# A change to a kernel

A Trainium2 kernel in raw Bass. Each change is traced through the code before it is run; then its result is given, and at the end why.

## The inputs

From the reference program:

~~~python
D_MODEL = 1024
BATCH = 1
SEQ = 512
DEPTH = 1
CHUNK = 64
N_META = 16
PAD_FRONT = (-N_META) % CHUNK
CONV_DIM = D_MODEL
CONV_WIDTH = 31
M_HEADS = 4
M_DV = D_MODEL // M_HEADS
M_DK = M_DV // 2
M_DIM = M_HEADS * M_DV
QK_SCALE = M_DK ** -0.5
N_EXPERTS = 32
TOP_K = 4
D_FF = D_MODEL
SWIGLU_ALPHA = 1.702
SWIGLU_LIMIT = 7.0
MOE_BLOCK = 128
NORM_EPS = 1e-5
NEG_GATE = -1.0e4
GLU_OFF = 0
Q_OFF = GLU_OFF + 2 * CONV_DIM
K_OFF = Q_OFF + M_HEADS * M_DK
V_OFF = K_OFF + M_HEADS * M_DK
I_OFF = V_OFF + M_DIM
F_OFF = I_OFF + M_HEADS
O_OFF = F_OFF + M_HEADS
GC_OFF = O_OFF + M_DIM
GM_OFF = GC_OFF + D_MODEL
N_IN = GM_OFF + D_MODEL
kernel_name = 'hybrid_conformer_mlstm_moe_block'
_drawn_inputs = setup_inputs
def setup_inputs(seed: int = 0) -> dict:
    key = jax.random.key(seed)
    ks = jax.random.split(key, 24)
    D = D_MODEL
    nrm = jax.random.normal
    b_in = 0.02 * nrm(ks[4], (DEPTH, N_IN), jnp.float32)
    b_in = b_in.at[:, F_OFF:O_OFF].add(jnp.linspace(3.0, 6.0, M_HEADS))
    return {
        'x': nrm(ks[0], (BATCH, SEQ, D), jnp.float32),
        'meta_tokens': nrm(ks[1], (N_META, D), jnp.float32),
        'norm_mix_g': 1.0 + 0.02 * nrm(ks[2], (DEPTH, D), jnp.float32),
        'w_in': nrm(ks[3], (DEPTH, D, N_IN), jnp.float32) * D ** -0.5,
        'b_in': b_in,
        'conv_dw_w': nrm(ks[5], (DEPTH, CONV_WIDTH, CONV_DIM), jnp.float32) * CONV_WIDTH ** -0.5,
        'conv_dw_b': 0.02 * nrm(ks[6], (DEPTH, CONV_DIM), jnp.float32),
        'conv_ln_g': 1.0 + 0.02 * nrm(ks[7], (DEPTH, CONV_DIM), jnp.float32),
        'conv_ln_b': 0.02 * nrm(ks[8], (DEPTH, CONV_DIM), jnp.float32),
        'conv_pw_w': nrm(ks[9], (DEPTH, CONV_DIM, D), jnp.float32) * CONV_DIM ** -0.5,
        'conv_pw_b': 0.02 * nrm(ks[10], (DEPTH, D), jnp.float32),
        'mlstm_norm_g': 1.0 + 0.02 * nrm(ks[11], (DEPTH, M_DIM), jnp.float32),
        'mlstm_out_w': nrm(ks[12], (DEPTH, M_DIM, D), jnp.float32) * M_DIM ** -0.5,
        'w_out': nrm(ks[13], (DEPTH, D, D), jnp.float32) * D ** -0.5,
        'norm_ffn_g': 1.0 + 0.02 * nrm(ks[14], (DEPTH, D), jnp.float32),
        'router_w': nrm(ks[15], (DEPTH, D, N_EXPERTS), jnp.float32) * D ** -0.5,
        'router_b': 0.01 * nrm(ks[16], (DEPTH, N_EXPERTS), jnp.float32),
        'expert_w1': nrm(ks[17], (DEPTH, N_EXPERTS, D, 2 * D_FF), jnp.float32) * D ** -0.5,
        'expert_b1': 0.02 * nrm(ks[18], (DEPTH, N_EXPERTS, 2 * D_FF), jnp.float32),
        'expert_w2': nrm(ks[19], (DEPTH, N_EXPERTS, D_FF, D), jnp.float32) * D_FF ** -0.5,
        'expert_b2': 0.02 * nrm(ks[20], (DEPTH, N_EXPERTS, D), jnp.float32),
        'final_norm_g': 1.0 + 0.02 * nrm(ks[21], (D,), jnp.float32),
    }
def setup_inputs(seed=0):
    import zlib
    import numpy as np
    out = dict(_drawn_inputs(seed))
    spreads = {}
    factors = {'expert_b1': 5.495, 'expert_b2': 6.268, 'final_norm_g': 2.746}
    for name, (base, spread) in spreads.items():
        noise = np.random.default_rng([zlib.crc32(name.encode()), seed]).standard_normal(out[name].shape)
        drawn = base * np.exp(spread * noise) if base else spread * noise
        out[name] = jnp.asarray(drawn.astype(out[name].dtype))
    for name, factor in factors.items():
        out[name] = (out[name] * factor).astype(out[name].dtype)
    return out
~~~

## The kernel

This version passes the check below. Parts that the changes do not touch are left out, as marked.

~~~python
import concourse.bass as bass
from concourse import mybir
from contextlib import ExitStack
import numpy as np
F32 = mybir.dt.float32
F32R = mybir.dt.float32r
BF16 = mybir.dt.bfloat16
I32 = mybir.dt.int32
U32 = mybir.dt.uint32
ACT = mybir.ActivationFunctionType
ALU = mybir.AluOpType
AX = mybir.AxisListType
P = 128
D = 1024
SEQ = 512
META = 16
NT = META + SEQ
HALF = NT // 2
KT = D // P
TT = SEQ // P
HEADS = 4
DV = D // HEADS
DK = DV // 2
VW = DV + 1
CHUNKS = TT + 1
CONV_W = 31
CONV_STEPS = CONV_W + 1
# ... lines 28 to 37 left out
GRP = 256
# ... lines 39 to 49 left out
F_ROW = 32
W_ROW, FLOOR_ROW = 32, 64
ROWS = 96
GLU_PAIR, QK_PAIR, V_PAIR, SIG_PAIR, PW_PAIR, OW_PAIR, WO_PAIR = 0, 4, 6, 8, 14, 16, 18
B_A, B_Q, B_SIG, LN_G, LN_B, PW_B, MN_G, DW_B = 0, 16, 24, 48, 56, 64, 72, 80
VEC_ROWS = 88
N_VECS = 12
# ... lines 57 to 59 left out
PASSES = -(-SEQ // SLOTS)
PARTS = 3
NONE = 1 << 14
RING = 12
W1C = KT
LATE = 3
# ... lines 66 to 72 stand in the diff
                 conv_pw_w, conv_pw_b, mlstm_norm_g, mlstm_out_w, w_out, norm_ffn_g, router_w, router_b,
                 expert_w1, expert_b1, expert_w2, expert_b2, final_norm_g, out):
    ctx = ExitStack()
    with ctx:
        def sem(name):
            return ctx.enter_context(nc.semaphore(name))
# ... lines 79 to 93 left out
        u_hi, u_hi_at = take("u_hi", [P, KT, NT], F32R)
# ... lines 95 to 98 left out
        u_lo, u_lo_at = take("u_lo", [P, KT, NT], F32R)
        conv, conv_at = take("conv", [P, KT, SEQ])
        q_sb, q_at = take("q_sb", [P, HEADS, SEQ])
        k_sb, _ = take("k_sb", [P, HEADS, NT])
        v_sb, v_at = take("v_sb", [P, TT, HEADS, VW])
        v_meta, _ = take("v_meta", [META, HEADS, VW])
# ... lines 105 to 109 left out
        cols, _ = take("cols", [P, CHUNKS, ROWS])
        decay, _ = take("decay", [P, HEADS, TT])
        ident, _ = take("ident", [P, P])
        mean_w, _ = take("mean_w", [P, P])
        maskpos, _ = take("maskpos", [P, P])
        taps, _ = take("taps", [P, KT, CONV_W])
        vec, _ = take("vec", [P, VEC_ROWS])
        small, _ = take("small", [P, 64])
        assert top[0] <= limit, (top[0], limit)
        x_sb = at("x_sb", [P, TT, D], F32, gates_at)
        g_bc = at("g_bc", [P, D], F32, gates_at + chan)
        meta_sb = at("meta_sb", [META, D], F32, gates_at + chan + size([P, D]))
        square_out = at("square_out", [P, D], F32, gates_at + chan + 2 * size([P, D]))
        vec_rows = at("vec_rows", [VEC_ROWS, P], F32, conv_at)
        tap_rows = at("tap_rows", [CONV_W, D], F32, conv_at + size([P, P]))
        wif = at("wif", [P, KT, P], F32, v_at)
        wif_hi = at("wif_hi", [P, KT, P], F32R, v_at + size([P, KT, P]))
        wif_lo = at("wif_lo", [P, KT, P], F32R, v_at + 2 * size([P, KT, P]))
        rows_at, row = v_at + 3 * size([P, KT, P]), size([HEADS, NT])
        i_row = at("i_row", [HEADS, NT], F32, rows_at)
        f_row = at("f_row", [HEADS, NT], F32, rows_at + row)
        t_row = at("t_row", [HEADS, NT], F32, rows_at + 2 * row)
        keep_row = at("keep_row", [HEADS, NT], F32, q_at)
        b_row = at("b_row", [HEADS, NT], F32, q_at + row)
        e_row = at("e_row", [HEADS, NT], F32, q_at + 2 * row)
        sg = at("sg", [P, 2, HALF], F32, probs_at)
        EVEN, ODD = 6, 7
        vb_bc = at("vb_bc", [P, D], F32, probs_at + size([P, D]))
        gate_rows = at("gate_rows", [P, NT], F32, state_at)
        m_row = at("m_row", [HEADS, NT], F32, state_at + row)
        inter_row = at("inter_row", [HEADS, NT], F32, state_at + 2 * row)
        squares = at("squares", [P, KT, SEQ], F32, gates_at + 2 * chan)
        channel_sum = at("channel_sum", [P, SEQ], F32, h_tok_at + size([P, SEQ]))
# ... lines 143 to 188 left out
        earlier = in_stage("earlier", [P, P], BF16)
# ... lines 190 to 220 left out
        if_bias = small[:, 11:12]
        m_prev = small[0:HEADS, 12:17]
        minus_m_end = small[0:HEADS, 17:22]
# ... lines 224 to 227 left out
        q_bias = small[:, 38:42]
# ... lines 229 to 233 left out
        banks = ctx.enter_context(nc.psum_tensor("banks", [P, 8, 512], F32)).ap()
        x_in = [sem(f"x_in{i}") for i in range(TT)]
        meta_in, g_in, vecs_in, ifw_in, vb_in = sem("meta_in"), sem("g_in"), sem("vecs_in"), sem("ifw_in"), sem("vb_in")
        consts_made, ifw_zeroed = sem("consts_made"), sem("ifw_zeroed")
        squared, rstd_made, scaled = sem("squared"), sem("rstd_made"), sem("scaled")
        u_transposed, u_hi_made, u_lo_made = sem("u_transposed"), sem("u_hi_made"), sem("u_lo_made")
        vecs_transposed, vecs_made = sem("vecs_transposed"), sem("vecs_made")
        ifw_hi_made, ifw_lo_made, if_mm, if_rows = sem("ifw_hi_made"), sem("ifw_lo_made"), sem("if_mm"), sem("if_rows")
# ... lines 242 to 245 left out
        glu_sig = sem("glu_sig")
        glu_out = sem("glu_out")
        qk_out, v_out = sem("qk_out"), sem("v_out")
        sig_out = sem("sig_out")
        conv_step, dve_step, act_step, pool_step = sem("conv_step"), sem("dve_step"), sem("act_step"), sem("pool_step")
        abs_f, softplus, m_rows, gate_rows_made = sem("abs_f"), sem("softplus"), sem("m_rows"), sem("gate_rows_made")
        ln_mm, centered, squares_made, summed_up, var_made, rstd_bc_made = sem("ln_mm"), sem("centered"), sem("squares_made"), sem("summed_up"), sem("var_made"), sem("rstd_bc_made")
        normed, silu_made, silu_hi_made, silu_lo_made = sem("normed"), sem("silu_made"), sem("silu_hi_made"), sem("silu_lo_made")
        cols_mm, cols_made = sem("cols_mm"), sem("cols_made")
# ... lines 255 to 277 left out
        def w_source(stage_pair, s, j):
            m, a0, b0, step = {
                QK_PAIR: (w_in[0], Q_OFF, K_OFF, GRP),
                V_PAIR: (w_in[0], V_OFF, V_OFF + GRP, 2 * GRP),
                PW_PAIR: (conv_pw_w[0], 0, GRP, 2 * GRP),
                OW_PAIR: (mlstm_out_w[0], 0, GRP, 2 * GRP),
# ... lines 284 to 289 stand in the diff
        IDX = 3 + TG
        last_part = slice(NE * (PARTS - 1), NE * PARTS)
        block = ctx.enter_context(nc.Block())
        @block.sync
        def _(sp):
# ... lines 295 to 299 left out
            def load_glu(n, first=False):
                for s in range(2):
                    if not first:
                        sp.wait_ge(w_lo_made[s], n)
                    for part, off in enumerate((0, GATE_OFF)):
                        cols = win[:, :, bass.ds(n * GRP + (off + P * s), P)]
                        sp.dma_start(stage[:, s, :, P * part:P * (part + 1)], cols).then_inc(w_in_sem[s], 16)
            win = w_in[0].rearrange("(k p) n -> p k n", p=P)
            xt = x[0].rearrange("(i p) d -> i p d", p=P)
            for i in range(TT):
                sp.dma_start(x_sb[:, i], xt[i]).then_inc(x_in[i], 16)
            sp.dma_start(meta_sb, meta_tokens).then_inc(meta_in, 16)
# ... lines 312 to 316 left out
            for r, src, n in rows:
                sp.dma_start(vec_rows[r:r + n], src.rearrange("(r c) -> r c", c=P)).then_inc(vecs_in, 16)
            sp.dma_start(tap_rows, conv_dw_w[0]).then_inc(vecs_in, 16)
            with nc.allow_non_contiguous_dma(reason="8 biases"):
                for r, off in ((0, I_OFF), (F_ROW, F_OFF)):
                    sp.dma_start(if_bias[r:r + HEADS], b2[off:off + HEADS].rearrange("(r c) -> r c", c=1)).then_inc(vecs_in, 16)
# ... lines 323 to 334 left out
            def load_chunk(e, c):
                if c < W1C:
                    src = expert_w1[0, bass.ds(e, 1), P * c:P * (c + 1), :].rearrange("e p (g n) -> p (e g) n", g=2)
                    sp.dma_start(w1_ring[c], src).then_inc(ring_in[c], 16)
                else:
                    m = c - W1C
                    src = expert_w2[0, bass.ds(e, 1), 2 * P * m:2 * P * (m + 1), :].rearrange("e (k p) n -> p (e k) n", p=P)
# ... lines 342 to 402 left out
        def _(pool):
            steps = [0]
            def chain(ins):
                steps[0] += 1
                ins.then_inc(pool_step, 1)
                pool.wait_ge(pool_step, steps[0])
# ... lines 409 to 427 left out
            def rstd(rows, sums, to, n, done=None):
                chain(nc.gpsimd.tensor_scalar(to, sums, 1.0 / n, EPS, ALU.mult, ALU.add))
                ins = nc.gpsimd.tensor_tensor(to, to, minus_half[0:rows].to_broadcast([rows, to.shape[1]]), ALU.pow)
# ... lines 431 to 503 left out
            def carry_wait(i):
                nc.gpsimd.tensor_tensor(carrier[:, 1 + i:2 + i], carrier[:, 0:1], carrier[:, 0:1], ALU.add).then_inc(idx_step, 1)
# ... lines 506 to 512 left out
            with pool.Fori(0, passes) as q:
                with pool.Fori(0, NE) as e:
# ... lines 515 to 518 left out
                    for t in range(TG):
                        pool.wait_ge(y_made, n * TG + (t + 2))
                        carry_wait(1 + t)
                        pool.indirect_dma_start(out=y_dram, out_offset=bass.IndirectOffsetOnAxis(ap=row_now[:, t:t + 1], axis=0),
# ... lines 523 to 525 left out
            for i in range(TT):
                pool.wait_ge(squared, CHUNKS + TT + i + 1)
                rstd(P, f_square[:, i:i + 1], f_rstd[:, i:i + 1], D, rstd_made)
        def u2T_part(act, i):
            for f in range(2):
# ... lines 531 to 533 left out
                nc.scalar.activation(u2T[:, i % 2, 4 * f:4 * f + 4], banks[:, 4 * (1 - i % 2) + f].rearrange("p (k t) -> p k t", t=P),
                                     ACT.Copy).then_inc(u2T_made, 1)
        @block.scalar
        def _(act):
            steps = [0]
            def chain(ins):
                steps[0] += 1
                ins.then_inc(act_step, 1)
                act.wait_ge(act_step, steps[0])
            act.dma_start(g_bc, norm_mix_g.to_broadcast([P, D])).then_inc(g_in, 16)
            def split_hi(n, s):
                act.wait_ge(w_in_sem[s], w_loads(n))
                act.wait_ge(mm_done, pair_tick(n, 8 if s else 2) - PAIR_TICKS)
                nc.scalar.activation(w_hi[:, s], stage[:, s], ACT.Copy).then_inc(w_hi_made[s], 1)
            for i in range(CHUNKS):
                n = P if i < TT else META
                act.wait_ge(x_in[i] if i < TT else meta_in, 16)
                src = x_sb[:, i] if i < TT else meta_sb
                if i:
# ... lines 553 to 593 stand in the diff
                    unit = 2 * ct + h
# ... lines 595 to 616 stand in the diff
                split_hi(V_PAIR + j + 1, 0)
                split_hi(V_PAIR + j + 1, 1)
            def sigmoid_pair(j):
                n = SIG_PAIR + j
                for s in range(2):
                    for c in range(GT):
                        act.wait_ge(mm_done, pair_tick(n, (5 + 3 * c) if s else 1 + c))
                        t = 2 * s + c
                        nc.scalar.activation(gates[:, bass.ds(4 * j + t, 1), :], banks[:, 4 + c:5 + c], ACT.Sigmoid,
# ... lines 626 to 632 stand in the diff
            with act.Fori(0, 2) as j:
                sigmoid_pair(j)
                head_exp(j)
            act.wait_ge(centered, 1)
            act.wait_ge(conv_step, CONV_STEPS * KT)
            nc.scalar.activation(squares, conv, ACT.Square).then_inc(squares_made, 1)
            with act.Fori(2, 4) as j:
                sigmoid_pair(j)
                head_exp(j)
            act.wait_ge(summed_up, 2)
            sigmoid_pair(4)
            for k in range(KT):
                act.wait_ge(normed, k + 1)
                nc.scalar.activation(conv[:, k], conv[:, k], ACT.Silu, scale=vec[:, LN_G + k:LN_G + k + 1],
                                     bias=vec[:, LN_B + k:LN_B + k + 1]).then_inc(silu_made, 1)
            sigmoid_pair(5)
            def scaled_keys(c):
                n = P if c else META
                act.wait_ge(kt_mm, c + 1)
                act.wait_ge(outer_mm, HEADS * c)
                for h in range(HEADS):
                    nc.scalar.activation(kw_sb[0:n, h], banks[0:n, 1, P * h:P * (h + 1)], ACT.Copy,
                                         scale=cols[0:n, c, W_ROW + h:W_ROW + h + 1]).then_inc(kw_made, 1)
            scaled_keys(0)
            for i in range(TT):
                act.wait_ge(den_made, i + 1)
                act.wait_ge(ht_mm, 2 * i)
                for h in range(HEADS):
                    nc.scalar.activation(h_tok[:, h], banks[:, 4 + h, 0:DV], ACT.Square, scale=den_inv[:, h:h + 1],
# ... lines 662 to 666 left out
                for h in range(HEADS):
                    nc.scalar.activation(h_tok[:, h], banks[:, 4 + h, 0:DV], ACT.Copy,
                                         scale=head_scale[:, h:h + 1]).then_inc(tok_made, 1)
                for f in range(2):
                    act.wait_ge(ht_gated, 2 * i + f + 1)
                    nc.scalar.activation(h_hi[:, 4 * f:4 * f + 4, P * i:P * (i + 1)],
                                         gates[:, OG + 4 * f:OG + 4 * f + 4, P * i:P * (i + 1)], ACT.Copy).then_inc(h_hi_made, 1)
                act.wait_ge(silu_made, KT)
                act.wait_ge(mm_done, pair_tick(SIG_PAIR + 5, 8))
                for k in SILU_TILES[i]:
                    nc.scalar.activation(silu_hi[:, k], conv[:, k], ACT.Copy).then_inc(silu_hi_made, 1)
# ... lines 678 to 719 left out
            with act.Fori(0, passes) as q:
                with act.Fori(0, NE) as e:
                    n = q * NE + e
                    act.wait_ge(bias_mm, n * 2 + 1)
                    nc.scalar.activation(bias1, banks[:, 3].rearrange("p (h n) -> p h n", h=2), ACT.Copy).then_inc(bias_made, 1)
                    act.wait_ge(bias_mm, n * 2 + 2)
                    nc.scalar.activation(bias2, banks[:, 4, 0:GRP], ACT.Copy).then_inc(bias_made, 1)
                    pick_rows(e + 1)
                    def sigmoid(t):
                        act.wait_ge(glu_made, n * TG + (t + 1))
                        nc.scalar.activation(sig[:, t], hid[:, t, 0:GRP], ACT.Sigmoid, scale=ALPHA).then_inc(sig_made, 1)
                    def take_actT(t):
                        act.wait_ge(act_mm, n * TG + (t + 1))
                        nc.scalar.activation(actT.rearrange("p (j h) s -> p h j s", h=2)[:, :, :, 32 * t:32 * (t + 1)],
                                             banks[:, 6 + t % 2, 0:2 * P].rearrange("p (h j s) -> p h j s", h=2, j=CG),
                                             ACT.Copy).then_inc(actT_made, 1)
# ... lines 736 to 741 left out
                    for m in range(2):
                        nc.scalar.activation(xT[:, 4 * m:4 * m + 4], banks[:, m, 0:4 * SLOTS].rearrange("p (k s) -> p k s", s=SLOTS),
                                             ACT.Copy).then_inc(xT_made, 1)
# ... lines 745 to 749 left out
        def _(pe):
            def product(dst, stationary, moving, k):
                a, b = stationary
                c, d = moving
                for n, (l, r) in enumerate(((a, c), (b, c), (a, d))):
                    last = nc.tensor.matmul(dst, l, r, start=(k == 0 and n == 0), stop=(k == KT - 1 and n == 2))
                return last
            def weights(s, k, c):
                return w_hi[:, s, k, P * c:P * (c + 1)], w_lo[:, s, k, P * c:P * (c + 1)]
            def channel_tile(s, c, src, dst, span, ticks=None):
                hi, lo = src
                for k in range(KT):
                    last = product(dst, weights(s, k, c), (hi[:, k, span], lo[:, k, span]), k)
                if ticks:
                    last.then_inc(mm_done, ticks)
            u = (u_hi, u_lo)
            halves = [slice(HALF * h, HALF * (h + 1)) for h in range(2)]
            main = slice(META, NT)
            pe.wait_ge(consts_made, 1)
# ... lines 769 to 811 stand in the diff
                    for c in range(GT):
                        if s == 0:
                            if j:
# ... lines 815 to 828 stand in the diff
                    last = product(dst, (hi[:, k, span], lo[:, k, span]), (w_hi[:, s, k], w_lo[:, s, k]), k)
                if ticks:
                    last.then_inc(mm_done, ticks)
            for j in range(2):
                for s in range(2):
                    wait_weights(V_PAIR + j, s)
                    for i in range(TT + 1):
                        if j and s == 0:
                            pe.wait_ge(v_out, i + 1)
                        elif s == 0:
                            pe.wait_ge(qk_out, (7, 8, 9, 10, 12)[i])
                        span = slice(META + P * i, META + P * (i + 1)) if i < TT else slice(0, P)
                        token_tile(s, u, banks[:, V_BANKS[i], GRP * s:GRP * (s + 1)], span,
                                   (2 if i == TT else 1) if s else (2 if i == TT else None))
# ... lines 843 to 849 stand in the diff
                    wait_weights(j + SIG_PAIR, s)
                    for c in range(GT):
                        tile = 4 * j + 2 * s + c
                        if tile >= 2:
                            pe.wait_ge(sig_out, tile - 1)
                        else:
                            pe.wait_ge(v_out, 2 * (TT + 1))
                        channel_tile(s, c, u, banks[:, 4 + c], main, 3 if s else 1)
            def head(h):
                pe.wait_ge(head_out, h + 1)
                if h == 0:
                    pe.wait_ge(cols_made, 1)
                sel = ident[0:HEADS, h:h + 1].to_broadcast([HEADS, P])
                nc.tensor.matmul(banks[:, 1], sel, m_row[:, main], start=True, stop=True)
                nc.tensor.matmul(banks[:, 2], sel, inter_row[:, main], start=True, stop=True)
                for i in range(TT):
                    last = nc.tensor.matmul(banks[:, 3, P * i:P * (i + 1)], k_sb[:, h, META + P * i:META + P * (i + 1)],
                                            q_sb[:, h, P * i:P * (i + 1)], start=True, stop=True)
# ... lines 868 to 871 left out
            pe.wait_ge(summed_up, 1)
            nc.tensor.matmul(banks[:, 0], mean_w, channel_sum, start=True, stop=True).then_inc(ln_mm, 1)
# ... lines 874 to 876 left out
            pe.wait_ge(summed_up, 2)
# ... lines 878 to 888 left out
            pe.wait_ge(conv_step, CONV_STEPS * KT)
# ... lines 890 to 916 left out
            for i in range(TT):
# ... lines 918 to 933 left out
                for f in range(2):
# ... lines 935 to 938 left out
                    for d in range(4):
                        hd, part = (4 * f + d) // 2, d % 2
# ... lines 941 to 957 left out
            for j in range(2):
                if j:
                    pe.wait_ge(ow_out, KT)
                for s in range(2):
                    wait_weights(WO_PAIR + j, s)
                    if j == 0 and s == 0:
                        for k in range(KT):
                            pe.wait_ge(mix_lo_made, k + 1)
                            for i in range(TT):
                                span = slice(P * i, P * (i + 1))
# ... lines 968 to 975 left out
            def row_transposes(i):
                pe.wait_ge(u2_made, i + 1)
                for f in range(2):
                    if i >= 2:
                        pe.wait_ge(u2T_made, 2 * (i - 2) + f + 1)
                    for k in range(4):
                        col = P * (4 * f + k)
# ... lines 983 to 1019 left out
            with pe.Fori(0, passes) as q:
                with pe.Fori(0, NE) as e:
# ... lines 1022 to 1055 left out
                    def transposes(t):
# ... lines 1057 to 1059 left out
                        for h in range(2):
                            last = nc.tensor.transpose(banks[:, 6 + t % 2, P * h:P * (h + 1)], act_v[:, t, P * h:P * (h + 1)], ident)
# ... lines 1062 to 1082 left out
        def scale_out(dve, i):
            if i == 0:
                dve.wait_ge(last_g_in, 16)
            dve.wait_ge(rstd_made, CHUNKS + TT + i + 1)
            nc.vector.scalar_tensor_tensor(out=h_res[:, i], in0=h_res[:, i], scalar=f_rstd[:, i:i + 1], in1=last_g,
                                           op0=ALU.mult, op1=ALU.mult).then_inc(out_made, 1)
        @block.vector
        def _(dve):
            steps = [0]
            def chain(ins):
                steps[0] += 1
# ... lines 1094 to 1133 stand in the diff
                    ct, w = divmod(step, CONV_STEPS)
                    even, odd, src = banks[:, EVEN], banks[:, ODD], conv_in[:, ct, min(w, CONV_W - 1):min(w, CONV_W - 1) + SEQ]
                    if w >= 2:
                        dve.wait_ge(conv_step, step - 1)
                    elif ct:
                        dve.wait_ge(conv_step, CONV_STEPS * ct)
                    if w == 0:
                        dve.wait_ge(glu_out, 2 * ct + 2)
                        nc.vector.tensor_scalar(even, src, taps[:, ct, 0:1], vec[:, DW_B + ct:DW_B + ct + 1],
                                                ALU.mult, ALU.add).then_inc(conv_step, 1)
                    elif w == 1:
                        nc.vector.tensor_scalar(odd, src, taps[:, ct, 1:2], None, ALU.mult).then_inc(conv_step, 1)
                    elif w < CONV_W:
                        acc = odd if w % 2 else even
                        to = conv[:, ct] if w == CONV_W - 2 else acc
                        nc.vector.scalar_tensor_tensor(out=to, in0=src, scalar=taps[:, ct, w:w + 1], in1=acc,
                                                       op0=ALU.mult, op1=ALU.add).then_inc(conv_step, 1)
                    else:
                        dve.wait_ge(conv_step, step)
                        nc.vector.tensor_tensor(conv[:, ct], even, conv[:, ct], ALU.add).then_inc(conv_step, 1)
                conv_at_step[0] += count
            dve.wait_ge(vecs_made, 3)
            for unit in range(2 * KT):
# ... lines 1157 to 1166 stand in the diff
                    dve.wait_ge(vb_in, 16)
                for i in range(TT + 1):
                    dve.wait_ge(mm_done, pair_tick(V_PAIR + j, 3 + i + (i == TT)))
                    n, dst = (P, v_sb[:, i]) if i < TT else (META, v_meta)
                    nc.vector.tensor_tensor(dst[:, 2 * j:2 * j + 2, 0:DV], banks[0:n, V_BANKS[i]].rearrange("p (h v) -> p h v", v=DV),
                                            vb_bc[0:n, 512 * j:512 * (j + 1)].rearrange("p (h v) -> p h v", v=DV),
                                            ALU.add).then_inc(v_out, 1)
                    conv_on(TAPS_BETWEEN_V)
            chain(nc.vector.memset(v_sb[:, :, :, DV:VW], 1.0))
            chain(nc.vector.memset(v_meta[:, :, DV:VW], 1.0))
            for j in range(2):
# ... lines 1178 to 1185 stand in the diff
                for i in range(TT):
                    nc.vector.scalar_tensor_tensor(out=probs[:, one, P * i:P * (i + 1)], in0=banks[:, 1:2, P * i:P * (i + 1)],
                                                   scalar=cols[:, i + 1, one], in1=maskpos.unsqueeze(1), op0=ALU.subtract,
                                                   op1=ALU.max).then_inc(e_made, 1)
                nc.vector.tensor_copy(decay[:, one], banks[:, 2:3, P - 1::P])
                nc.vector.tensor_tensor(q_sb[:, one], q_sb[:, one], banks[:, 2:3], ALU.mult)
# ... lines 1192 to 1199 stand in the diff
            nc.vector.tensor_reduce(square_total, squares.rearrange("p k t -> p t k"), axis=AX.X, op=ALU.add).then_inc(summed_up, 1)
            with dve.Fori(2, 4) as h:
                head_probs(h)
            dve.wait_ge(ln_mm, 2)
            nc.vector.tensor_scalar(ln_rstd, banks[:, 0, 0:TT], EPS, None, ALU.add).then_inc(var_made, 1)
            dve.wait_ge(ln_mm, 3)
            for k in range(KT):
                nc.vector.tensor_tensor(conv[:, k], conv[:, k], banks[:, 0], ALU.mult).then_inc(normed, 1)
            def update_state(c):
                for h in range(HEADS):
                    dve.wait_ge(outer_mm, HEADS * c + h + 1)
                    src = banks[:, 2 + h % 2, 0:VW]
                    if c == 0:
                        nc.vector.tensor_copy(state[:, h], src).then_inc(state_out, 1)
                    else:
                        dve.wait_ge(h_mm, HEADS * (c - 1) + h + 1)
                        nc.vector.scalar_tensor_tensor(out=state[:, h], in0=state[:, h], scalar=decay[:, h, c - 1:c], in1=src,
                                                       op0=ALU.mult, op1=ALU.add).then_inc(state_out, 1)
            update_state(0)
            for i in range(TT):
# ... lines 1220 to 1223 left out
                chain(nc.vector.scalar_tensor_tensor(out=den_inv, in0=den, scalar=-1.0, in1=cols[:, i + 1, FLOOR_ROW:FLOOR_ROW + HEADS],
                                                     op0=ALU.mult, op1=ALU.max))
                chain(nc.vector.tensor_tensor(den_inv, den_inv, den, ALU.max))
# ... lines 1227 to 1229 left out
                for f in range(2):
# ... lines 1231 to 1233 left out
                    nc.vector.tensor_tensor(og, og, banks[:, f].rearrange("p (d t) -> p d t", t=P), ALU.mult).then_inc(ht_gated, 1)
                for f in range(2):
                    dve.wait_ge(h_hi_made, 2 * i + f + 1)
                    span = (slice(None), slice(4 * f, 4 * f + 4), slice(P * i, P * (i + 1)))
                    nc.vector.tensor_tensor(h_lo[span], gates[:, OG:OG + KT][span], h_hi[span].bitcast(F32),
                                            ALU.subtract).then_inc(h_lo_made, 1)
                for k in SILU_TILES[i]:
                    dve.wait_ge(silu_hi_made, k + 1)
                    nc.vector.tensor_tensor(silu_lo[:, k], conv[:, k], silu_hi[:, k].bitcast(F32), ALU.subtract).then_inc(silu_lo_made, 1)
            for j in range(2):
                for t in range(4):
                    dve.wait_ge(mm_done, pair_tick(PW_PAIR + j, (1 + t) if t < 2 else 3 * t - 1))
                    g = gates[:, GC + 4 * j + t]
                    nc.vector.scalar_tensor_tensor(out=g, in0=banks[:, PW_BANKS[t]], scalar=vec[:, PW_B + 4 * j + t:PW_B + 4 * j + t + 1],
                                                   in1=g, op0=ALU.add, op1=ALU.mult).then_inc(pw_out, 1)
# ... lines 1249 to 1342 left out
            for i in range(TT):
                dve.wait_ge(y_loaded[i], 16)
                for j in range(TOPK):
                    if i == TT - 1 and j == 2:
                        dve.wait_ge(y_loaded[TT], 16)
                    ins = nc.vector.scalar_tensor_tensor(out=h_res[:, i], in0=y_in[:, i, j], scalar=gate_w[:, i, j:j + 1], in1=h_res[:, i],
# ... lines 1349 to 1377 left out
~~~

## The check

Each version is built for the chip and then run in the instruction-level simulator with its race detector on. The run must end, and the outputs must be finite and agree with the reference within bounds. A version can fail by a data race, a semaphore race, a deadlock, NaN or inf, wrong values, a read of memory that it has not written, or a refusal by the build. The simulator fills memory that was never written with NaN and refuses most reads of bytes that still belong to an earlier tile. The race detector takes semaphore waits and drains, with what follows from them, as order. Queue order serves between TensorE's matmuls and transposes, except in the row-tile case below; on another engine it does not order a compute instruction's write after an earlier compute instruction's read, whatever the distance. It also counts as data races, when nothing orders them, two engines on one PSUM bank and 32-partition quadrant, reads included; two matmuls from different row tiles of one tiling mode into one bank and quadrant; and two Pool instructions in which different Q7 cores both read or both write the same 16 partitions, the cores being counted from each operand's start partition. A wait on an engine's compute instruction covers its earlier compute instructions. Most reads of SBUF or PSUM bytes last written under another tensor's name are refused, padding included.

## Change 1, to the kernel above

~~~diff
--- before.py
+++ after.py
@@ -66,7 +66,8 @@
 RC = DFF * 2
 SILU_TILES = ((0, 1), (2, 3, 4), (5, 6, 7), ())
 PW_BANKS = (2, 3, 6, 7)
-V_BANKS = (2, 3, 4, 5, 0)
+V_BANKS = (4, 5, 0, 1, 2)
+GATES_AFTER = 4
 def chunk_span(c):
     return (0, META) if c == 0 else (META + P * (c - 1), META + P * c)
 def hybrid_block(nc, x, meta_tokens, norm_mix_g, w_in, b_in, conv_dw_w, conv_dw_b, conv_ln_g, conv_ln_b,
@@ -284,6 +285,8 @@
                 WO_PAIR: (w_out[0], 0, GRP, 2 * GRP),
             }[stage_pair]
             return m.rearrange("(k p) n -> p k n", p=P)[:, :, bass.ds(j * step + (b0 if s else a0), GRP)]
+        def slot_of(unit):
+            return (unit + (unit >= GATES_AFTER)) % 3
         def w_loads(n):
             return 32 * min(n + 1, QK_PAIR) + 16 * max(n + 1 - QK_PAIR, 0)
         SIG_OFFS = (GC_OFF, O_OFF, GM_OFF)
@@ -553,41 +556,46 @@
                     act.wait_ge(squared, i)
                 nc.scalar.activation(square_out[0:n], src, ACT.Square, accum_out=square_sum[0:n, i:i + 1]).then_inc(squared, 1)
             for j in range(2 * TT + 1):
+                if j == TT:
+                    split_hi(0, 0)
                 act.wait_ge(u_transposed, j + 1)
                 i, h = j // 2, j % 2
-                dst, src = (u_hi[:, 4 * h:4 * h + 4, META + P * i:META + P * (i + 1)], banks[:, j % 4].rearrange("p (k t) -> p k t", t=P)) \
-                    if i < TT else (u_hi[:, :, 0:META], banks[:, j % 4, 0:KT * META].rearrange("p (k t) -> p k t", t=META))
+                dst, src = (u_hi[:, 4 * h:4 * h + 4, META + P * i:META + P * (i + 1)], banks[:, j % 6].rearrange("p (k t) -> p k t", t=P)) \
+                    if i < TT else (u_hi[:, :, 0:META], banks[:, j % 6, 0:KT * META].rearrange("p (k t) -> p k t", t=META))
                 nc.scalar.activation(dst, src, ACT.Copy).then_inc(u_hi_made, 1)
+            split_hi(0, 1)
             act.wait_ge(ifw_in, 32)
             nc.scalar.activation(wif_hi, wif, ACT.Copy).then_inc(ifw_hi_made, 1)
-            split_hi(0, 0)
-            split_hi(0, 1)
             act.wait_ge(vecs_transposed, 1)
-            nc.scalar.activation(vec, banks[:, 4, 0:VEC_ROWS], ACT.Copy).then_inc(vecs_made, 1)
+            nc.scalar.activation(vec, banks[:, 6, 0:VEC_ROWS], ACT.Copy).then_inc(vecs_made, 1)
             act.wait_ge(vecs_transposed, 2)
-            nc.scalar.activation(taps, banks[:, 5, 0:KT * CONV_W].rearrange("p (k w) -> p k w", w=CONV_W), ACT.Copy).then_inc(vecs_made, 1)
+            nc.scalar.activation(taps, banks[:, 7, 0:KT * CONV_W].rearrange("p (k w) -> p k w", w=CONV_W), ACT.Copy).then_inc(vecs_made, 1)
             act.wait_ge(vecs_made, 1)
             nc.scalar.activation(q_bias, vec[:, B_Q:B_Q + HEADS], ACT.Copy, scale=QK_SCALE).then_inc(vecs_made, 1)
-            act.wait_ge(if_mm, 1)
-            act.wait_ge(vecs_in, 16 * N_VECS)
-            for h in range(2):
-                span = slice(HALF * h, HALF * (h + 1))
-                nc.scalar.activation(f_row[:, span], banks[F_ROW:F_ROW + HEADS, 6 + h, 0:HALF], ACT.Identity,
-                                     bias=if_bias[F_ROW:F_ROW + HEADS]).then_inc(if_rows, 1)
-                nc.scalar.activation(i_row[:, span], banks[0:HEADS, 6 + h, 0:HALF], ACT.Identity,
-                                     bias=if_bias[0:HEADS]).then_inc(if_rows, 1)
-            act.wait_ge(abs_f, 1)
-            chain(nc.scalar.activation(e_row, t_row, ACT.Exp, scale=-1.0))
-            nc.scalar.activation(t_row, e_row, ACT.Ln, bias=1.0).then_inc(softplus, 1)
-            act.wait_ge(m_rows, 1)
-            for c in range(CHUNKS):
-                a, b = chunk_span(c)
-                nc.scalar.activation(gate_rows[W_ROW:W_ROW + HEADS, a:b], gate_rows[0:HEADS, a:b], ACT.Exp,
-                                     bias=minus_m_end[:, c:c + 1]).then_inc(gate_rows_made, 1)
-                if c:
-                    nc.scalar.activation(inter_row[:, a:b], m_row[:, a:b], ACT.Exp, scale=-1.0,
-                                         bias=m_prev[:, c:c + 1]).then_inc(gate_rows_made, 1)
-            nc.scalar.activation(gate_rows[FLOOR_ROW:FLOOR_ROW + HEADS], b_row, ACT.Exp, scale=-1.0).then_inc(gate_rows_made, 1)
+            def gate_inputs():
+                act.wait_ge(if_mm, 1)
+                act.wait_ge(vecs_in, 16 * N_VECS)
+                for h in range(2):
+                    span = slice(HALF * h, HALF * (h + 1))
+                    bank = 2 * (GATES_AFTER % 3) + h
+                    nc.scalar.activation(f_row[:, span], banks[F_ROW:F_ROW + HEADS, bank, 0:HALF], ACT.Identity,
+                                         bias=if_bias[F_ROW:F_ROW + HEADS]).then_inc(if_rows, 1)
+                    nc.scalar.activation(i_row[:, span], banks[0:HEADS, bank, 0:HALF], ACT.Identity,
+                                         bias=if_bias[0:HEADS]).then_inc(if_rows, 1)
+            def forget_logs():
+                act.wait_ge(abs_f, 1)
+                chain(nc.scalar.activation(e_row, t_row, ACT.Exp, scale=-1.0))
+                nc.scalar.activation(t_row, e_row, ACT.Ln, bias=1.0).then_inc(softplus, 1)
+            def gate_weights():
+                act.wait_ge(m_rows, 1)
+                for c in range(CHUNKS):
+                    a, b = chunk_span(c)
+                    nc.scalar.activation(gate_rows[W_ROW:W_ROW + HEADS, a:b], gate_rows[0:HEADS, a:b], ACT.Exp,
+                                         bias=minus_m_end[:, c:c + 1]).then_inc(gate_rows_made, 1)
+                    if c:
+                        nc.scalar.activation(inter_row[:, a:b], m_row[:, a:b], ACT.Exp, scale=-1.0,
+                                             bias=m_prev[:, c:c + 1]).then_inc(gate_rows_made, 1)
+                nc.scalar.activation(gate_rows[FLOOR_ROW:FLOOR_ROW + HEADS], b_row, ACT.Exp, scale=-1.0).then_inc(gate_rows_made, 1)
             for ct in range(KT):
                 n, s = ct // 2, ct % 2
                 for h in range(2):
@@ -595,22 +603,28 @@
                     act.wait_ge(mm_done, pair_tick(n, (5 + 3 * h) if s else 1 + h))
                     if unit >= 2:
                         act.wait_ge(glu_out, unit - 1)
-                    nc.scalar.activation(sg[:, h], banks[:, 2 * (unit % 3) + 1, 0:HALF], ACT.Sigmoid,
+                    nc.scalar.activation(sg[:, h], banks[:, 2 * slot_of(unit) + 1, 0:HALF], ACT.Sigmoid,
                                          bias=vec[:, KT + ct:KT + ct + 1]).then_inc(glu_sig, 1)
+                    if unit == GATES_AFTER - 1:
+                        gate_inputs()
+                    elif unit == GATES_AFTER:
+                        forget_logs()
+                    elif unit == GATES_AFTER + 3:
+                        gate_weights()
                 split_hi(n + 1, s)
             for j in range(2):
                 n = QK_PAIR + j
                 for c in range(GT):
                     act.wait_ge(mm_done, pair_tick(n, 1 + c))
                     hd = 2 * j + c
-                    nc.scalar.activation(q_sb[:, hd], banks[:, 2 + c], ACT.Identity, bias=q_bias[:, hd:hd + 1],
+                    nc.scalar.activation(q_sb[:, hd], banks[:, 4 + c], ACT.Identity, bias=q_bias[:, hd:hd + 1],
                                          scale=QK_SCALE).then_inc(qk_out, 1)
                 split_hi(n + 1, 0)
                 for c in range(GT):
                     act.wait_ge(mm_done, pair_tick(n, 5 + 3 * c))
                     hd = 2 * j + c
                     for h in range(2):
-                        nc.scalar.activation(k_sb[:, hd, HALF * h:HALF * (h + 1)], banks[:, (4 + 2 * c + h) % 6, 0:HALF], ACT.Identity,
+                        nc.scalar.activation(k_sb[:, hd, HALF * h:HALF * (h + 1)], banks[:, 2 * c + h, 0:HALF], ACT.Identity,
                                              bias=vec[:, B_Q + HEADS + hd:B_Q + HEADS + hd + 1]).then_inc(qk_out, 1)
                 split_hi(n + 1, 1)
             for j in range(2):
@@ -626,7 +640,7 @@
                                              bias=vec[:, bass.ds(4 * j + (B_SIG + t), 1)]).then_inc(sig_out, 1)
                     split_hi(n + 1, s)
             act.wait_ge(cols_mm, 1)
-            nc.scalar.activation(cols, banks[:, 1, 0:CHUNKS * ROWS].rearrange("p (c r) -> p c r", r=ROWS), ACT.Copy).then_inc(cols_made, 1)
+            nc.scalar.activation(cols, banks[:, 3, 0:CHUNKS * ROWS].rearrange("p (c r) -> p c r", r=ROWS), ACT.Copy).then_inc(cols_made, 1)
             def head_exp(h):
                 act.wait_ge(e_made, TT * (h + 1))
                 nc.scalar.activation(probs[:, bass.ds(h, 1)], probs[:, bass.ds(h, 1)], ACT.Exp, scale=-1.0).then_inc(d_made, 1)
@@ -769,43 +783,50 @@
             for j in range(2 * TT + 1):
                 i, h = j // 2, j % 2
                 pe.wait_ge(scaled, i + 1)
-                if j >= 4:
-                    pe.wait_ge(u_lo_made, j - 3)
+                if j >= 6:
+                    pe.wait_ge(u_lo_made, j - 5)
                 if i < TT:
                     for k in range(4):
                         col = P * (4 * h + k)
-                        last = nc.tensor.transpose(banks[:, j % 4, P * k:P * (k + 1)], x_sb[:, i, col:col + P], ident)
+                        last = nc.tensor.transpose(banks[:, j % 6, P * k:P * (k + 1)], x_sb[:, i, col:col + P], ident)
                 else:
                     for k in range(KT):
-                        last = nc.tensor.transpose(banks[:, j % 4, META * k:META * (k + 1)], meta_sb[:, P * k:P * (k + 1)],
+                        last = nc.tensor.transpose(banks[:, j % 6, META * k:META * (k + 1)], meta_sb[:, P * k:P * (k + 1)],
                                                    ident[0:META, 0:META])
                 last.then_inc(u_transposed, 1)
-            pe.wait_ge(vecs_in, 16 * N_VECS)
-            nc.tensor.transpose(banks[:, 4, 0:VEC_ROWS], vec_rows, ident[0:VEC_ROWS, 0:VEC_ROWS]).then_inc(vecs_transposed, 1)
-            for k in range(KT):
-                last = nc.tensor.transpose(banks[:, 5, CONV_W * k:CONV_W * (k + 1)], tap_rows[:, P * k:P * (k + 1)],
-                                           ident[0:CONV_W, 0:CONV_W])
-            last.then_inc(vecs_transposed, 1)
             pe.wait_ge(u_lo_made, 2 * TT + 1)
-            pe.wait_ge(ifw_lo_made, 1)
-            for h in range(2):
+            def vector_columns():
+                pe.wait_ge(vecs_in, 16 * N_VECS)
+                nc.tensor.transpose(banks[:, 6, 0:VEC_ROWS], vec_rows, ident[0:VEC_ROWS, 0:VEC_ROWS]).then_inc(vecs_transposed, 1)
                 for k in range(KT):
-                    last = product(banks[:, 6 + h, 0:HALF], (wif_hi[:, k], wif_lo[:, k]),
-                                   (u_hi[:, k, halves[h]], u_lo[:, k, halves[h]]), k)
-            last.then_inc(if_mm, 1)
+                    last = nc.tensor.transpose(banks[:, 7, CONV_W * k:CONV_W * (k + 1)], tap_rows[:, P * k:P * (k + 1)],
+                                               ident[0:CONV_W, 0:CONV_W])
+                last.then_inc(vecs_transposed, 1)
+            def gate_products():
+                pe.wait_ge(ifw_lo_made, 1)
+                pe.wait_ge(glu_out, GATES_AFTER - 2)
+                for h in range(2):
+                    for k in range(KT):
+                        last = product(banks[:, 2 * (GATES_AFTER % 3) + h, 0:HALF], (wif_hi[:, k], wif_lo[:, k]),
+                                       (u_hi[:, k, halves[h]], u_lo[:, k, halves[h]]), k)
+                last.then_inc(if_mm, 1)
             def wait_weights(n, s):
                 pe.wait_ge(w_lo_made[s], n + 1)
-            pe.wait_ge(if_rows, 4)
-            pe.wait_ge(vecs_made, 2)
             for ct in range(KT):
                 s = ct % 2
                 wait_weights(ct // 2, s)
                 for h in range(2):
                     unit = 2 * ct + h
-                    if unit >= 3:
-                        pe.wait_ge(glu_out, unit - 2)
-                    channel_tile(s, 0, u, banks[:, 2 * (unit % 3), 0:HALF], halves[h])
-                    channel_tile(s, 1, u, banks[:, 2 * (unit % 3) + 1, 0:HALF], halves[h], 3 if s else 1)
+                    if unit == 1:
+                        vector_columns()
+                    if unit == GATES_AFTER:
+                        gate_products()
+                    if unit == GATES_AFTER + 2:
+                        pe.wait_ge(if_rows, 4)
+                    elif unit >= 3:
+                        pe.wait_ge(glu_out, unit - 2 + (GATES_AFTER <= unit < GATES_AFTER + 2))
+                    channel_tile(s, 0, u, banks[:, 2 * slot_of(unit), 0:HALF], halves[h])
+                    channel_tile(s, 1, u, banks[:, 2 * slot_of(unit) + 1, 0:HALF], halves[h], 3 if s else 1)
             for j in range(2):
                 for s in range(2):
                     wait_weights(QK_PAIR + j, s)
@@ -815,14 +836,14 @@
                                 pe.wait_ge(qk_out, 1 + c)
                             else:
                                 pe.wait_ge(glu_out, 2 * KT - 2)
-                            channel_tile(0, c, u, banks[:, 2 + c], main, 1)
+                            channel_tile(0, c, u, banks[:, 4 + c], main, 1)
                         else:
                             if j:
                                 pe.wait_ge(qk_out, 4 + 2 * c)
                             else:
                                 pe.wait_ge(glu_out, 2 * KT - 1 + c)
                             for h in range(2):
-                                channel_tile(1, c, u, banks[:, (4 + 2 * c + h) % 6, 0:HALF], halves[h], 3 if h else None)
+                                channel_tile(1, c, u, banks[:, 2 * c + h, 0:HALF], halves[h], 3 if h else None)
             def token_tile(s, src, dst, span, ticks=None):
                 hi, lo = src
                 for k in range(KT):
@@ -843,7 +864,7 @@
             pe.wait_ge(gate_rows_made, 2 * CHUNKS)
             for c in range(CHUNKS):
                 a = chunk_span(c)[0]
-                last = nc.tensor.transpose(banks[:, 1, ROWS * c:ROWS * (c + 1)], gate_rows[0:ROWS, a:a + P], ident[0:ROWS, 0:ROWS])
+                last = nc.tensor.transpose(banks[:, 3, ROWS * c:ROWS * (c + 1)], gate_rows[0:ROWS, a:a + P], ident[0:ROWS, 0:ROWS])
             last.then_inc(cols_mm, 1)
             def sigmoid_tiles(j):
                 for s in range(2):
@@ -1094,40 +1115,49 @@
                 ins.then_inc(dve_step, 1)
                 dve.wait_ge(dve_step, steps[0])
             dve.wait_ge(g_in, 16)
-            for i in range(CHUNKS):
+            def scaled_rows(i):
                 dve.wait_ge(rstd_made, i + 1)
                 rows, n = (x_sb[:, i], P) if i < TT else (meta_sb, META)
                 nc.vector.scalar_tensor_tensor(out=rows, in0=rows, scalar=row_rstd[0:n, i:i + 1], in1=g_bc[0:n],
                                                op0=ALU.mult, op1=ALU.mult).then_inc(scaled, 1)
-            for j in range(2 * TT + 1):
+            def low_part(j):
                 dve.wait_ge(u_hi_made, j + 1)
                 i, h = j // 2, j % 2
                 if i < TT:
                     span = (slice(None), slice(4 * h, 4 * h + 4), slice(META + P * i, META + P * (i + 1)))
-                    src = banks[:, j % 4].rearrange("p (k t) -> p k t", t=P)
+                    src = banks[:, j % 6].rearrange("p (k t) -> p k t", t=P)
                 else:
                     span = (slice(None), slice(None), slice(0, META))
-                    src = banks[:, j % 4, 0:KT * META].rearrange("p (k t) -> p k t", t=META)
+                    src = banks[:, j % 6, 0:KT * META].rearrange("p (k t) -> p k t", t=META)
                 nc.vector.tensor_tensor(u_lo[span], src, u_hi[span].bitcast(F32), ALU.subtract).then_inc(u_lo_made, 1)
+            for i in range(CHUNKS):
+                scaled_rows(i)
+                if i >= 2:
+                    low_part(2 * (i - 2))
+                    low_part(2 * (i - 2) + 1)
+            for j in range(2 * (CHUNKS - 2), 2 * TT + 1):
+                low_part(j)
             dve.wait_ge(consts_made, 6)
             for c in range(CHUNKS):
                 a = chunk_span(c)[0]
                 chain(nc.vector.memset(keep_row[:, a:a + 1], 0.0))
-            dve.wait_ge(if_rows, 4)
-            nc.vector.scalar_tensor_tensor(out=t_row, in0=f_row, scalar=-1.0, in1=f_row, op0=ALU.mult, op1=ALU.max).then_inc(abs_f, 1)
-            dve.wait_ge(softplus, 1)
-            chain(nc.vector.scalar_tensor_tensor(out=f_row, in0=f_row, scalar=0.0, in1=t_row, op0=ALU.min, op1=ALU.subtract))
-            chain(nc.vector.tensor_tensor_scan(b_row, keep_row, f_row, 0.0, ALU.mult, ALU.add))
-            chain(nc.vector.tensor_tensor(gate_rows[0:HEADS], i_row, b_row, ALU.subtract))
-            chain(nc.vector.memset(m_prev[:, 0:1], 0.0))
-            for c in range(CHUNKS):
-                a, b = chunk_span(c)
-                ar = gate_rows[0:HEADS, a:b]
-                chain(nc.vector.tensor_tensor_scan(m_row[:, a:b], ar, ar, m_prev[:, c:c + 1], ALU.max, ALU.max))
-                if c + 1 < CHUNKS:
-                    chain(nc.vector.tensor_tensor(m_prev[:, c + 1:c + 2], b_row[:, b - 1:b], m_row[:, b - 1:b], ALU.add))
-            chain(nc.vector.tensor_scalar(minus_m_end, m_row[:, META - 1::P], -1.0, None, ALU.mult))
-            nc.vector.tensor_tensor(b_row, b_row, m_row, ALU.add).then_inc(m_rows, 1)
+            def forget_sizes():
+                dve.wait_ge(if_rows, 4)
+                nc.vector.scalar_tensor_tensor(out=t_row, in0=f_row, scalar=-1.0, in1=f_row, op0=ALU.mult, op1=ALU.max).then_inc(abs_f, 1)
+            def gate_scans():
+                dve.wait_ge(softplus, 1)
+                chain(nc.vector.scalar_tensor_tensor(out=f_row, in0=f_row, scalar=0.0, in1=t_row, op0=ALU.min, op1=ALU.subtract))
+                chain(nc.vector.tensor_tensor_scan(b_row, keep_row, f_row, 0.0, ALU.mult, ALU.add))
+                chain(nc.vector.tensor_tensor(gate_rows[0:HEADS], i_row, b_row, ALU.subtract))
+                chain(nc.vector.memset(m_prev[:, 0:1], 0.0))
+                for c in range(CHUNKS):
+                    a, b = chunk_span(c)
+                    ar = gate_rows[0:HEADS, a:b]
+                    chain(nc.vector.tensor_tensor_scan(m_row[:, a:b], ar, ar, m_prev[:, c:c + 1], ALU.max, ALU.max))
+                    if c + 1 < CHUNKS:
+                        chain(nc.vector.tensor_tensor(m_prev[:, c + 1:c + 2], b_row[:, b - 1:b], m_row[:, b - 1:b], ALU.add))
+                chain(nc.vector.tensor_scalar(minus_m_end, m_row[:, META - 1::P], -1.0, None, ALU.mult))
+                nc.vector.tensor_tensor(b_row, b_row, m_row, ALU.add).then_inc(m_rows, 1)
             conv_at_step = [0]
             def conv_on(count):
                 for step in range(conv_at_step[0], conv_at_step[0] + count):
@@ -1157,10 +1187,14 @@
                 ct, h = unit // 2, unit % 2
                 dve.wait_ge(glu_sig, unit + 1)
                 nc.vector.scalar_tensor_tensor(out=conv_in[:, ct, PADL + HALF * h:PADL + HALF * (h + 1)],
-                                               in0=banks[:, 2 * (unit % 3), 0:HALF], scalar=vec[:, ct:ct + 1], in1=sg[:, h],
+                                               in0=banks[:, 2 * slot_of(unit), 0:HALF], scalar=vec[:, ct:ct + 1], in1=sg[:, h],
                                                op0=ALU.add, op1=ALU.mult).then_inc(glu_out, 1)
                 if unit:
                     conv_on(TAPS_GLU)
+                if unit == GATES_AFTER - 1:
+                    forget_sizes()
+                elif unit == GATES_AFTER + 2:
+                    gate_scans()
             conv_on(TAPS_QK)
             def take_v(j):
                 if j == 0:
@@ -1178,8 +1212,6 @@
                 conv_on(TAPS_BEFORE_V)
                 take_v(j)
             conv_on(CONV_STEPS * KT - conv_at_step[0])
-            dve.wait_ge(conv_step, CONV_STEPS * KT)
-            nc.vector.tensor_reduce(channel_sum, conv.rearrange("p k t -> p t k"), axis=AX.X, op=ALU.add).then_inc(summed_up, 1)
             def head_probs(h):
                 one = bass.ds(h, 1)
                 dve.wait_ge(head_mm, h + 1)
@@ -1192,8 +1224,10 @@
                 dve.wait_ge(d_made, h + 1)
                 nc.vector.tensor_tensor(probs[:, one], probs[:, one], banks[:, 3:4], ALU.mult).then_inc(head_out, 1)
             dve.wait_ge(cols_made, 1)
-            with dve.Fori(0, 2) as h:
-                head_probs(h)
+            head_probs(0)
+            dve.wait_ge(conv_step, CONV_STEPS * KT)
+            nc.vector.tensor_reduce(channel_sum, conv.rearrange("p k t -> p t k"), axis=AX.X, op=ALU.add).then_inc(summed_up, 1)
+            head_probs(1)
             dve.wait_ge(ln_mm, 1)
             nc.vector.tensor_tensor(conv, conv, banks[:, 0:1].to_broadcast([P, KT, SEQ]), ALU.subtract).then_inc(centered, 1)
             dve.wait_ge(squares_made, 1)
~~~

### Trace

1. Hunks in order.
 - `V_BANKS` becomes (4, 5, 0, 1, 2), and `GATES_AFTER = 4` and `slot_of` are new.
 - ACT: `split_hi(0, 0)` moves to j == 4 and `split_hi(0, 1)` ahead of `wif_hi`. The transposes rotate over six banks. `vec` and `taps` come from banks 6 and 7. Gate work is split into three functions called after units 3, 4 and 7.
 - ACT: q is read from banks 4+c, k from banks 2c+h, and `cols` from bank 3.
 - PE: the same banks, with `vector_columns` at unit 1 and `gate_products` at unit 4. The waits `if_rows, 4` and `vecs_made, 2` before the GLU loop are gone, and the first returns at unit 6.
 - DVE: `scaled_rows` and `low_part` interleave, and the gate functions follow units 3 and 6. `channel_sum` moves between `head_probs(0)` and `head_probs(1)`, which become Python calls.

2. Transposes, j = 0..8, use banks 0,1,2,3,4,5,0,1,2. For j=6 the wait is `u_lo_made` ≥ 1, which is `low_part(0)`, the last reader of bank 0. For j=8 it is 3, bank 2's reader. ACT's read precedes DVE's through `u_hi_made`. `pe.wait_ge(u_lo_made, 2 * TT + 1)` then clears all six banks before unit 0.

3. Does the DVE interleave cover each j once without stalling? i=2 takes j=0,1; i=3 takes 2,3; i=4 takes 4,5; the tail `range(6, 9)` takes 6,7,8. `low_part(0)` needs `u_hi_made` 1, hence `scaled` 1, already issued. At j=6 PE needs `scaled` 4 and `u_lo_made` 1; DVE does `low_part(0)` at i=2, before `scaled_rows(3)`, with no dependence back. ACT's `split_hi(0, 0)` at j=4 needs 32 on `w_in_sem[0]`, fed by `load_glu(0, first)`, which has no wait of its own. The SP call site is left out. The wait on `mm_done` for pair 0 has no earlier pair to wait for. This does not stall.

4. Start order. ACT waits on `vecs_transposed` after `wif_hi`. PE issues those transposes before unit 1, after unit 0, which needs `w_lo_made[0]` ≥ 1. Its input `w_hi_made[0]` is already given at j=4. The code making `w_lo` and `wif_lo` is left out; whichever it does first, both `w_hi` halves and `wif_hi` come before ACT's wait on PE. No cycle appears.

5. Is the removed `vecs_made, 2` needed? It protected PSUM reuse. Banks 6 and 7 are next written by DVE's convolution (EVEN, ODD), after `dve.wait_ge(vecs_made, 3)`, which follows both ACT reads. PE next writes 6 and 7 far later. `vec_rows` and `tap_rows` lie under `conv`; DVE writes `conv[:, 0]` first at w=29, again after `vecs_made` 3. ACT's own read of `vec` follows `act.wait_ge(vecs_made, 1)`. That removal is safe.

6. GLU slots: units 0..3 use 0,1,2,0; units 4..9 use 2,0,1,2,0,1; unit 15 uses 1. By hand:
 - Unit 3 over unit 0 waits `glu_out` 1.
 - Gate products write banks 2 and 3 over unit 1 and wait `GATES_AFTER - 2` = 2, exactly unit 1.
 - Unit 4 over unit 2 waits 4-2+1 = 3.
 - Unit 5 over unit 3 waits 4.
 - Unit 6 over the gates waits `if_rows` 4, all four ACT reads.
 - Unit 7 over unit 4 waits 5.
 - Unit 8 over unit 5 waits 6.
 - Unit 15 over unit 12 waits 13.

 Since `glu_out` follows `glu_sig`, ACT's read of the odd bank is covered too. During `gate_inputs`, PE is on banks 4,5,0,1 and DVE on 0, 6 and 7, so banks 2 and 3 have no second party.

7. Can gates and weights wait in a ring? PE at ct=2 first takes `wait_weights(1, 0)`; ACT issued `split_hi(1, 0)` after unit 1, before `gate_inputs`. `split_hi(1, 1)` comes after `gate_inputs`, and PE needs it only at ct=3, after the gate products and units 4 and 5. DVE's `forget_sizes` after unit 3 waits on `if_rows`, which ACT gives once `if_mm` arrives; that needs only `glu_out` 2. ACT at unit 4 needs `glu_out` 3, then `abs_f`. DVE's `gate_scans` after unit 6 needs `softplus`, given after ACT's unit 4. ACT's `gate_weights` after unit 7 needs `m_rows`; unit 7's sigmoid needs only `glu_out` 6. The ring is open.

8. Aliases of the later gate work. `keep_row`, `b_row` and `e_row` lie in `q_sb`. ACT's last read of `b_row` now follows unit 7. The q write comes after units 8..15, whose `glu_sig` to `glu_out` round trips cover the read. `e_row`'s read is covered by `softplus` to `m_rows`. `i_row`, `f_row`, `t_row` and the `wif` tensors lie under `v_sb` and `v_meta`. DVE's reads are chained in `gate_scans`, and PE's reads are covered by `if_mm` and `if_rows`. DVE overwrites `f_row` after reading it in `forget_sizes`; `abs_f` to `softplus` orders that. `gate_rows_made` still totals 5+4+1 = 10 = 2 * CHUNKS. The chain counters follow the emission order.

9. QK banks. The last units 13, 14, 15 hold banks 4/5, 0/1, 2/3. Q waits `glu_out` 14 for banks 4 and 5. K waits 15 for 0/1 and 16 for 2/3. For j=1, Q waits `qk_out` 1 and 2, and K waits 4 and 6; these are the matching reads.

10. V banks 4,5,0,1,2 wait `qk_out` 7,8,9,10,12; the second pair's reads of those banks are 7,8,9,10,11. For j=1 `v_out` i+1 matches. In a bank, s=1 opens only after s=0 has finished its sum. The PSUM page of the Trainium skill says the first-matmul flag clears written bits, not data, so the s=0 columns stay.

11. `cols` in bank 3: its last reader is `qk_out` 12, awaited by PE at V's i=4. `head(0)` waits `cols_made` before writing bank 3. Banks 1 and 2 are now V banks; is `head(0)` after DVE's reads? `sigmoid_tiles(0)` waits `v_out` 10 for tiles 0 and 1. The calling loop is left out, but ACT's order is sigmoid pair, then head. Bank 2 already needed that order before, yet the order itself is not printed. Bank 0 for the mean product sits past those heads.

12. The moved reduction. `channel_sum` is written after `head_probs(0)`, following the `conv_step` wait. PE's wait for `summed_up` 1 is printed after the head definition. If two heads precede it, `head(1)` waits only `head_out` 2, given by `head_probs(0)`, and DVE needs nothing from PE for the sum. Were it before `head(1)`, the sum still comes before `head_probs(1)`. `bass.ds(0, 1)` with a Python number is the form `sigmoid_pair(4)` already uses. The waits h+1 keep their values. Who gives the first `head_out` is left out and untouched by the diff.

13. Weighing. No printed line yields a fault. The riskiest new access is the gate product into banks 2 and 3 amid the GLU rotation, closed by `pe.wait_ge(glu_out, GATES_AFTER - 2)` and by `pe.wait_ge(if_rows, 4)` at unit 6. What remains is the unprinted order of Pool and of the PE head calls. The forecast is that it passes.

Verdict before the run: it passes the check (chance of passing: 86 in 100).

### Result

The version passed the check. It also gave the right result on a Trainium2 chip.

## Why change 1 passed

A near version failed with a data race:

~~~text
PsumBankConflict: PSUM bank conflict (core 0): PE WRITE(banks) and the earlier DVE READ(banks) both use PSUM bank 2, partitions 0-31, and nothing orders them: the earlier instruction is DVE instruction #43 and engine PE is only synchronized with DVE instructions through #35.
[cut]
~~~

From that version to this one:

~~~diff
--- before.py
+++ after.py
@@ -1188,5 +1188,5 @@
                 dve.wait_ge(glu_sig, unit + 1)
                 nc.vector.scalar_tensor_tensor(out=conv_in[:, ct, PADL + HALF * h:PADL + HALF * (h + 1)],
-                                               in0=banks[:, 2 * (unit % 3), 0:HALF], scalar=vec[:, ct:ct + 1], in1=sg[:, h],
+                                               in0=banks[:, 2 * slot_of(unit), 0:HALF], scalar=vec[:, ct:ct + 1], in1=sg[:, h],
                                                op0=ALU.add, op1=ALU.mult).then_inc(glu_out, 1)
                 if unit:
~~~

The tightest place is the GLU rotation once the gate products take banks 2 and 3. PE, ACT and DVE must all name the same slot. PE writes and ACT reads by `slot_of(unit)`, and DVE's `in0=banks[:, 2 * slot_of(unit), 0:HALF]` agrees: unit 4 is in slot 2, bank 4.

PE's unit 6 goes to slot 1, bank 2. Besides its weights it waits only `if_rows, 4`, with `glu_out` 4 inherited from unit 5. That suffices because DVE's last read of bank 2 is unit 1, covered by `pe.wait_ge(glu_out, GATES_AFTER - 2)`.

In the near version DVE still used `unit % 3`. Its unit 4 then read bank 2, and PE had waited only for unit 3's `glu_out`. The message reports a PE write against an earlier DVE read in bank 2, with PE synchronized only through #35 while the read is #43. Likely that is unit 6's write against unit 4's read; the message does not name the units.

The deciding rule is that two engines on one bank and quadrant must be ordered. The message and the PSUM page of the Trainium skill both give it. The chip run of this version was right; the near version on a chip is not run.

The trace in hindsight. The forecast was right. Step 6 decided it with its slot and wait table, though it never quoted DVE's `in0` index, the line the near version broke.

Step 6, "DVE on 0, 6 and 7": incomplete. ACT's unit 3 waited only `glu_out` 2, so DVE may still be reading unit 2's bank 4; banks 2 and 3 stay free.

Step 7, "that needs only `glu_out` 2": `gate_products` also waits `ifw_lo_made, 1`. "unit 7's sigmoid needs only `glu_out` 6": it also waits `mm_done`. Neither closes a cycle.

Steps 3, 4, 11 and 12 leaned on left-out lines: the first `load_glu` call, the `w_lo` and `wif_lo` producers, the PE head calls and the first `head_out`. The pass settles those doubts for the simulator, and the chip run gave the right result.

To carry over. When a change shifts a PSUM slot rotation to make room for other products, check that every writer and reader computes the same slot for units on both sides of the shift, and recount which reads each reuse wait covers.
